# A change to a kernel

A Trainium2 kernel in raw Bass. Each change is traced through the code before it is run; then its result is given, and at the end why.

## The inputs

From the reference program:

~~~python
D_MODEL = 1024
BATCH = 1
SEQ = 128
DEPTH = 1
DEC_BATCH = 1
DEC_SEQ = 512
PAST_LEN = 128
GRID_W = 64
MLSTM_WIDTH = 1024
MLSTM_HEADS = 4
MLSTM_HEAD_DIM = MLSTM_WIDTH // MLSTM_HEADS
MLSTM_CHUNK = 64
S5_WIDTH = 512
S5_GROUP = 16
S5_GROUPS = S5_WIDTH // S5_GROUP
S5_STATE = 64
N_EXPERTS = 16
EXPERT_FF = 1536
CAPACITY_FACTOR = 2
N_DIRS = 2
N_MOD = 6
EPS = 1e-6
IN_SPLITS = [MLSTM_WIDTH, 2 * MLSTM_WIDTH, 3 * MLSTM_WIDTH, 4 * MLSTM_WIDTH,
             4 * MLSTM_WIDTH + 4 * MLSTM_HEADS,
             4 * MLSTM_WIDTH + 4 * MLSTM_HEADS + S5_WIDTH,
             4 * MLSTM_WIDTH + 4 * MLSTM_HEADS + S5_WIDTH + D_MODEL]
IN_COLS = 4 * MLSTM_WIDTH + 4 * MLSTM_HEADS + S5_WIDTH + 2 * D_MODEL
kernel_name = "hybrid_mlstm_s5_ec_diffusion_step"
~~~

The reference program's inputs, by name, type and shape:

~~~text
x_prompt: float32 [1, 128, 1024]
x_sample: float32 [1, 512, 1024]
state_mlstm_C: float32 [1, 1, 2, 4, 256, 256]
state_mlstm_n: float32 [1, 1, 2, 4, 256]
state_mlstm_m: float32 [1, 1, 2, 4]
state_s5_re: float32 [1, 1, 2, 32, 64]
state_s5_im: float32 [1, 1, 2, 32, 64]
c: float32 [1, 1024]
c_ctx: float32 [1024]
w_ada: float32 [1, 1024, 6144]
b_ada: float32 [1, 6144]
norm_mix: float32 [1, 1024]
norm_ffn: float32 [1, 1024]
w_in: float32 [1, 1024, 6672]
b_gate: float32 [1, 4, 4]
head_norm: float32 [1, 4, 256]
s5_a_re: float32 [1, 2, 32, 64]
s5_a_im: float32 [1, 2, 32, 64]
s5_log_dt: float32 [1, 2, 32]
s5_b_re: float32 [1, 32, 64, 16]
s5_b_im: float32 [1, 32, 64, 16]
s5_c_re: float32 [1, 2, 32, 16, 64]
s5_c_im: float32 [1, 2, 32, 16, 64]
s5_d: float32 [1, 512]
w_glu: float32 [1, 512, 512]
b_glu: float32 [1, 512]
w_pA: float32 [1, 1024, 1024]
w_pB: float32 [1, 512, 1024]
w_out: float32 [1, 1024, 1024]
w_router: float32 [1, 1024, 16]
b_router: float32 [1, 16]
w_e1: float32 [1, 16, 1024, 1536]
w_e3: float32 [1, 16, 1024, 1536]
w_e2: float32 [1, 16, 1536, 1024]
norm_final: float32 [1024]
~~~

## The kernel

This version passes the check below. Parts that the changes do not touch are left out, as marked.

~~~python
from contextlib import ExitStack
import numpy as np
import concourse.bass as bass
from concourse import mybir
F32 = mybir.dt.float32
F32R = mybir.dt.float32r
U32 = mybir.dt.uint32
I32 = mybir.dt.int32
ALU = mybir.AluOpType
ACT = mybir.ActivationFunctionType
AX = mybir.AxisListType
P = 128
D = 1024
KD = D // P
LAT, CTX = 512, 128
TOK = LAT + CTX
TH = TOK // 2
NT = TOK // P
H, DH = 4, 256
MW = H * DH
# ... lines 21 to 30 left out
NRAW = 3
NG, TJ, NJ = 4, 32, 3
# ... lines 33 to 40 left out
NSLOT = 3
# ... lines 42 to 49 left out
        self.eng, self.sem, self.n = eng, sem, 0
# ... lines 51 to 54 left out
def program(nc, ar, out):
    with ExitStack() as ctx:
        def sb(name, shape, dt=F32, stack=None):
            return (stack or ctx).enter_context(nc.sbuf_tensor(name, shape, dt))
        sems = {}
        def sem(name):
            if name not in sems:
                sems[name] = ctx.enter_context(nc.semaphore(name))
            return sems[name]
# ... lines 64 to 69 left out
        PS = [ctx.enter_context(nc.psum_tensor(f"bank{i}", [P, 512], F32)) for i in range(8)]
        par = sb("par", [P, PC_N])
        consts = sb("consts", [P, 3, P])
        ident, mask_f, mask_b = consts[:, 0, :], consts[:, 1, :], consts[:, 2, :]
# ... lines 74 to 77 left out
        xT = sb("xT", [P, KD, TOK])
        h_high = nc.alloc_sbuf_tensor_at("h_high", [P, KD, TOK], F32R, offset=xT_at)
# ... lines 80 to 85 stand in the diff
        gtab = spent[:, NT * E:NT * E + 2 * NRAW * KD].rearrange("p (w j k) -> p w j k", w=2, j=NRAW)
        hT_at = nc.sbuf_base
# ... lines 88 to 94 left out
        spare = place[:, 2 * NSLOT:3 * NRAW].rearrange("p x n -> p (x n)")
# ... lines 96 to 114 left out
        UNITS = 18
        def chunk_end(c):
            return UNITS * (c // 4) + ((4, 8, 13, 18)[c % 4] if c < 4 * H else (4, 6)[c - 4 * H])
# ... lines 118 to 121 left out
        def chunk_of(memory, c):
            if c < 4 * H:
                x, n, at = memory[:, 2 * (c % 4 // 2):2 * (c % 4 // 2) + 2], 512, 256 * (c % 2)
            else:
                x, n, at = memory[:, 0:2], 384, 256 * (c % 2)
            return x.rearrange("p x n -> p (x n)")[:, 0:KD * n].rearrange("p (k n) -> p k n", k=KD)[:, :, at:min(at + 256, n)]
# ... lines 128 to 151 left out
        landed, before, per_slot, last_in = [], [], [0] * (NSLOT + 1), [None] * (NSLOT + 1)
# ... lines 153 to 194 left out
        def act_ada(act, c, bank):
            act.wait_ge(sem("ada_done"), c + 1)
            act.activation(adar[:, c % 2, :], PS[bank][:, :], ACT.Copy).then_inc(sem("ada_row"), 1)
# ... lines 198 to 256 left out
        def act_modulate(act, n, dst, ks=range(KD)):
            for k in ks:
# ... lines 259 to 261 left out
                act.activation(dst[:, k, 0:LAT], sq[:, k % 2, 0:LAT], ACT.Identity,
                               scale=gain[:, n, k, 0:1], bias=modT[:, 24 * n + k, 0:1])
                act.activation(dst[:, k, LAT:TOK], sq[:, k % 2, LAT:TOK], ACT.Identity,
                               scale=gain[:, n, k, 1:2],
                               bias=modT[:, 24 * n + k, 1:2]).then_inc(sem("modulated"), 1)
# ... lines 267 to 287 left out
        with ExitStack() as st:
# ... lines 289 to 319 left out
            def _(act):
# ... lines 321 to 326 left out
                a(act.activation(t5[:, 0, :], s5p[:, 2, :], ACT.Exp))
                act.wait_ge(sem("s5_step"), 1)
                a(act.activation(t5[:, 3, :], t5[:, 1, :], ACT.Exp))
                act.activation(rho[:], t5[:, 1, :], ACT.Exp, scale=float(L)).then_inc(sem("s5_curve"), 1)
                act.wait_ge(sem("s5_step"), 2)
                a(act.activation(t5[:, 4, :], t5[:, 2, :], ACT.Sin))
                act.activation(t5[:, 5, :], t5[:, 2, :], ACT.Sin, scale=0.5).then_inc(sem("s5_curve"), 1)
# ... lines 334 to 355 left out
            def _(dve):
# ... lines 357 to 407 left out
                dve.tensor_reduce(sel4[:], ident.rearrange("p (g x) -> p x g", g=4)[:, 0:16, :], AX.X,
# ... lines 409 to 441 left out
        CB = W[:, 0, 0:2048].rearrange("p (r g x) -> p r g x", r=2, g=QG)
# ... lines 443 to 448 stand in the diff
            sp.wait_ge(sem(f"u_out{m % 2}"), 16 * (m // 2 + 1))
# ... lines 450 to 486 left out
        with ExitStack() as st:
# ... lines 488 to 533 left out
            def _(act):
                a = chain(act, "act")
                act.wait_ge(sem("gate_abs"), 1)
                a(act.activation(gt, gt, ACT.Exp, scale=-1.0))
                act.activation(gt, gt, ACT.Ln, bias=1.0).then_inc(sem("gate_ln"), 1)
                def out_u(m):
# ... lines 540 to 543 left out
                    act.activation(dst[:, 0:JL, :], PS[2 + m % 2][:, :].rearrange("p (j i) -> p j i", i=L), ACT.Copy)
                    act.activation(dst[:, JL:J, :], PS[4 + m % 2][:, 0:CTX].rearrange("p (j i) -> p j i", i=L),
                                   ACT.Copy).then_inc(sem("u_copied"), 1)
# ... lines 547 to 594 left out
        with ExitStack() as st:
# ... lines 596 to 598 left out
            CAo = spare[:, 4096:6144].rearrange("p (r g x) -> p r g x", r=2, g=QG)
# ... lines 600 to 602 left out
            T = sb("T", [P, QG, P], F32, st)
# ... lines 604 to 731 left out
            def _(act):
# ... lines 733 to 736 left out
                def turned_coefficients(q, r):
                    for b in range(2):
                        act.wait_ge(sem("cb_turned"), 4 * q + 2 * r + b + 1)
                        act.activation(CT[:, r, 4 * b:4 * b + 4, :].rearrange("p g j -> p (g j)"),
                                       PS[2 + b][:], ACT.Copy).then_inc(sem("ct_copied"), 1)
                def additions(q, r):
                    if q and r == 0:
                        act.wait_ge(sem("xp_copied"), q)
                    for b in range(2):
# ... lines 746 to 748 left out
                        act.activation(V[F, r, gg, 1:JL + 1], src[F, :, 0:JL], ACT.Copy)
                        act.activation(V[F, r, gg, JL + 2:NS_], src[F, :, JL:J], ACT.Copy)
                        act.activation(V[B, r, gg, 1:JL + 1], src[B, :, 0:JL][:, :, ::-1], ACT.Copy)
                        act.activation(V[B, r, gg, JL + 2:NS_], src[B, :, JL:J][:, :, ::-1],
                                       ACT.Copy).then_inc(sem("v_copied"), 1)
# ... lines 754 to 756 left out
                for d in range(2):
                    act.activation(R[:, 2 + d, 0:LAT], negM[:, d, 0:LAT], ACT.Exp, bias=gpar[:, 4 + d:5 + d])
                    ins = act.activation(R[:, 4 + d, :], cum[:, d, :], ACT.Exp, scale=-1.0)
# ... lines 760 to 762 left out
                for q in range(NQ):
# ... lines 764 to 766 left out
                    for x in range(4):
                        act.activation(Kt[:, x:QG:4, :],
                                       PS[6][32 * x:32 * x + GC, 0:2 * (2 * L - 1) * GC].rearrange("p (s n) -> p s n", s=2),
                                       ACT.Copy).then_inc(sem("lags_copied"), 1)
# ... lines 771 to 775 left out
                    for r in range(2):
                        dst = CAo[:, r].rearrange("p g (i c) -> p g i c", c=GC)
                        act.activation(dst[F], CA[F, r, :, 1:L + 1, :], ACT.Copy)
                        ins = act.activation(dst[B], CA[B, r, :, 0:L, :], ACT.Copy)
# ... lines 780 to 789 left out
                    for b in range(2):
                        act.wait_ge(sem("s5_y_done"), 2 * q + b + 1)
                        c0 = (QG * q + 4 * b) * GC
                        act.activation(zC[:, :, c0:c0 + 4 * GC].rearrange("p i (g c) -> p g i c", c=GC),
                                       PS[b][0:J, :].rearrange("p (g i c) -> p g i c", g=4, i=L),
                                       ACT.Copy).then_inc(sem("z_copied"), 1)
# ... lines 796 to 799 left out
            def _(dve):
# ... lines 801 to 803 left out
                for q in range(NQ):
# ... lines 805 to 833 left out
                    v(dve.tensor_tensor(kd[:], bc(s5d[:, g].unsqueeze(2), [GC, QG, GC]),
                                        bc(ident[0:GC, 0:GC].unsqueeze(1), [GC, QG, GC]), ALU.mult))
# ... lines 836 to 882 left out
        haT = spare[:, 0:KD * TOK].rearrange("p (k t) -> p k t", k=KD)
        with ExitStack() as st:
            qk = sb("qk", [P, 2, 4, TOK], F32, st)
            vt = sb("vt", [P, 2, NT, DH + 1], F32, st)
            og = sb("og", [P, 2, NT, DH], F32, st)
            PW = LAT * 5 // 2 + CTX
            Pm = sb("Pm", [P, 2, PW], F32, st)
            negMd = sq
            Qs = rsb[:, 0:2 * (DH + 1)].rearrange("p (b n) -> p b n", b=2)
            nd = sb("nd", [P, 2, DH + 1], F32, st)
            rr = sb("rr", [P, 2], F32, st)
            hacc = sb("hacc", [P, NT, DH], F32, st)
            junk = sb("junk", [P, DH], F32, st)
# ... lines 896 to 904 stand in the diff
            wgl = qk[:, 1].rearrange("p m t -> p (m t)")[:, 0:4 * SW].rearrange("p (k n) -> p k n", k=4)
# ... lines 906 to 912 stand in the diff
                sp.dma_start(wgl.rearrange("p k n -> p (k n)"), ar["w_glu"]).then_inc(sem("wglu_in"), 16)
                sp.dma_start(wr[:].rearrange("p k e -> p (k e)"), ar["w_router"]).then_inc(sem("wr_in"), 16)
                load_weights(sp, CH_H + 2)
                for h in range(H):
# ... lines 917 to 919 left out
                    for d in range(2):
                        sp.dma_start(C0[:, 2 * d:2 * d + 2, :], Cn[h, d]).then_inc(sem("c0_in"), 16)
                    load_weights(sp, CH_H + 2 * h + 4)
                load_weights(sp, CH_M + NSLOT)
# ... lines 924 to 938 stand in the diff
            @block.tensor
            def _(pe):
                def bank_free(u):
                    if u >= 3:
                        pe.wait_ge(sem("proj_copied"), u - 2)
                def turn_z(b):
                    if b >= 4:
                        pe.wait_ge(sem("z_in"), b - 3)
                    for i in range(4):
                        mm = pe.transpose(PS[4 + b % 4][:, i * J:(i + 1) * J],
                                          zC[:, 4 * (b % 2) + i, (b // 2) * P:(b // 2 + 1) * P], ident[0:J, 0:J])
# ... lines 950 to 976 left out
                def project_tokens(c, u):
                    pe.wait_ge(sem("split_low"), KD + c + 1)
                    high, low = chunk_high(c), chunk_low(c)
                    for t in range(NT):
                        bank_free(u)
                        tt = slice(t * P, (t + 1) * P)
                        for k in range(KD):
                            pe.matmul(PS[u % 3][:, 0:DH], h_high[:, k, tt], high[:, k, :], start=(k == 0), stop=False)
                            pe.matmul(PS[u % 3][:, 0:DH], h_high[:, k, tt], low[:, k, :], start=False, stop=False)
                            mm = pe.matmul(PS[u % 3][:, 0:DH], h_low[:, k, tt], high[:, k, :], start=False,
# ... lines 987 to 989 left out
                def proj_qk(h):
                    project_features(4 * h, UNITS * h)
                    project_features(4 * h + 1, UNITS * h + 4)
                def proj_vo(h):
                    project_tokens(4 * h + 2, UNITS * h + 8)
                    project_tokens(4 * h + 3, UNITS * h + 13)
# ... lines 996 to 1002 stand in the diff
                        pe.wait_ge(sem("glu_sig"), 4)
# ... lines 1004 to 1008 left out
                    pe.wait_ge(sem("proj_copied"), UNITS * h + 8)
                    for s in range(NT):
# ... lines 1011 to 1014 left out
                        for k in range(2):
                            if s < 4:
                                mm = pe.matmul(PS[6 + s % 2][:, :], qk[:, b, 2 + k, s * P:(s + 1) * P],
                                               qk[:, b, k, 0:LAT], start=(k == 0), stop=(k == 1))
                            else:
                                mm = pe.matmul(PS[5][:, 2 * P:3 * P], qk[:, b, 2 + k, LAT:TOK],
                                               qk[:, b, k, LAT:TOK], start=(k == 0), stop=(k == 1))
                        mm.then_inc(sem("scores_done"), 1)
                def values(h):
                    b = h % 2
                    pe.wait_ge(sem("p_ready"), NT * (h + 1))
                    pe.wait_ge(sem("proj_copied"), UNITS * h + 13)
                    if h == 0:
                        pe.wait_ge(sem("sel_ready"), 2)
                    pe.wait_ge(sem("c0_in"), 32 * (h + 1))
                    for n in range(10):
# ... lines 1031 to 1033 left out
                        if t < 4:
                            for k in range(2):
                                pe.matmul(PS[6 + d][:, 0:DH + 1], qk[:, b, k, t * P:(t + 1) * P],
# ... lines 1037 to 1040 left out
                        for s in ss:
# ... lines 1042 to 1044 left out
                                o = OFF[d][s] + (t - s if d == 0 else t) * P
                            mm = pe.matmul(PS[3 + d][:, 0:DH + 1], Pm[:, d, o:o + P], vt[:, b, s, :],
# ... lines 1047 to 1057 stand in the diff
                        for f in range(2):
                            for t in range(n):
# ... lines 1060 to 1072 stand in the diff
                    glu(m)
                pe.wait_ge(sem("split_low"), KD)
                proj_qk(0)
                proj_vo(0)
                for h in range(H):
# ... lines 1078 to 1080 left out
                    else:
                        project_features(4 * H, UNITS * H)
# ... lines 1083 to 1085 left out
                    else:
                        project_features(4 * H + 1, UNITS * H + 4)
                    turn(h)
            @block.scalar
            def _(act):
                a = chain(act, "act")
                def glu_sigmoid(m):
# ... lines 1093 to 1096 left out
                    act.activation(sg[:, m % 2, 0:LAT], PS[4 + m % 2][:, :], ACT.Sigmoid, bias=b)
                    act.activation(sg[:, m % 2, LAT:TOK], PS[6 + m % 2][:, 0:CTX], ACT.Sigmoid,
                                   bias=b).then_inc(sem("glu_sig"), 1)
                def round_weights(c):
                    if c < NCH:
                        have_weights(act, chunk_piece(c))
                        if c >= 2:
# ... lines 1104 to 1109 stand in the diff
                        act.wait_ge(sem("units_done"), u + 1)
                        act.activation(qk[:, h % 2, m, t], PS[u % 3][:, 0:TH], ACT.Copy,
                                       scale=DH ** -0.5 if m < 2 else 1.0).then_inc(sem("proj_copied"), 1)
                        if j % 4 == 0:
                            round_weights(4 * h + j // 4 + 1)
                def out_vo(h):
                    for j in range(2 * NT):
                        u = UNITS * h + 8 + j
                        act.wait_ge(sem("units_done"), u + 1)
                        if j < NT:
                            act.activation(vt[:, h % 2, j, 0:DH], PS[u % 3][:, 0:DH],
                                           ACT.Copy).then_inc(sem("proj_copied"), 1)
                        else:
                            act.activation(og[:, h % 2, j - NT, :], PS[u % 3][:, 0:DH],
                                           ACT.Sigmoid).then_inc(sem("proj_copied"), 1)
# ... lines 1125 to 1130 stand in the diff
                        act.activation(qk[:, 0, j // 2, j % 2 * TH:(j % 2 + 1) * TH], PS[u % 3][:, 0:TH],
                                       ACT.Sigmoid).then_inc(sem("proj_copied"), 1)
                        if j == 0:
                            round_weights(NCH - 1)
                def decays(h):
                    act.wait_ge(sem("negmd_ready"), h + 1)
                    for s in range(NT):
                        for d in range(2):
                            col = colT[:, s, d, h:h + 1]
# ... lines 1140 to 1146 stand in the diff
                            ins = act.activation(Pm[:, d, dg:dg + P], negMd[:, d, s * P:(s + 1) * P], ACT.Exp, bias=col)
                            if d == 0 and s < 3:
                                ins = act.activation(Pm[:, d, o + P:o + (4 - s) * P], PS[3][:, (s + 1) * P:LAT],
                                                     ACT.Exp, bias=col)
                            if d == 1 and s > 0:
                                ins = act.activation(Pm[:, d, o:o + s * P], PS[4][:, 0:s * P], ACT.Exp, bias=col)
                        ins.then_inc(sem("decay_ready"), 1)
                def inter(h):
                    for n in range(8):
# ... lines 1156 to 1159 left out
                        act.activation(Qs[:, d, :], PS[6 + d][:, 0:DH + 1], ACT.Copy,
                                       scale=colT[:, t, 2 + d, h:h + 1]).then_inc(sem("inter_ready"), 1)
# ... lines 1162 to 1164 left out
                def finish(h):
                    for r, bank in enumerate((5, 3, 4)):
                        act.wait_ge(sem("h_turned"), 3 * h + r + 1)
                        w = 256 if r < 2 else P
                        for f in range(2):
# ... lines 1170 to 1180 stand in the diff
                    act.activation(h_high[:, k, :], hT[:, k, :], ACT.Copy).then_inc(sem("split_high"), 1)
                round_weights(0)
# ... lines 1183 to 1203 left out
            def _(dve):
# ... lines 1205 to 1209 left out
                def weigh(h):
                    dve.wait_ge(sem("m_spread"), h + 1)
                    for d, mask in enumerate((mask_f, mask_b)):
                        dve.tensor_tensor(negMd[:, d, 0:LAT].rearrange("p (s t) -> p s t", s=4),
                                          PS[3 + d][:, :].rearrange("p (s t) -> p s t", s=4),
                                          bc(mask.unsqueeze(1), [P, 4, P]), ALU.add)
                        ins = dve.tensor_tensor(negMd[:, d, LAT:TOK], PS[5][:, d * P:(d + 1) * P], mask, ALU.add)
# ... lines 1217 to 1229 left out
                def combine(h):
                    for n in range(10):
                        t, d = n // 2, n % 2
                        dve.wait_ge(sem("pv_done"), 10 * h + n + 1)
                        if t < 4:
                            dve.wait_ge(sem("inter_ready"), 8 * h + n + 1)
                            dve.tensor_tensor(nd[:, d, :], PS[3 + d][:, 0:DH + 1], Qs[:, d, :],
                                              ALU.add).then_inc(sem("nd_ready"), 1)
                        else:
                            dve.tensor_copy(nd[:, d, :], PS[3 + d][:, 0:DH + 1]).then_inc(sem("nd_ready"), 1)
# ... lines 1240 to 1242 left out
                        v(dve.scalar_tensor_tensor(rr[:], nd[:, :, DH], -1.0, nd[:, :, DH], ALU.mult, ALU.max))
# ... lines 1244 to 1246 left out
                        v(dve.tensor_scalar(x, nd[:, 0, 0:DH], rr[:, 0:1], None, ALU.mult))
                        v(dve.scalar_tensor_tensor(x, nd[:, 1, 0:DH], rr[:, 1:2], x, ALU.mult, ALU.add))
                        dve.wait_ge(sem("proj_copied"), UNITS * h + 13 + t + 1)
                        v(dve.tensor_tensor(x, x, og[:, h % 2, t, :], ALU.mult))
                        v(dve.scalar_tensor_tensor(junk[:], x, 1.0, x, ALU.mult, ALU.mult, accum_out=ssq[:, t:t + 1]))
                def finish(h):
                    v(dve.tensor_scalar(ssq[:], ssq[:], 1.0 / DH, EPS, ALU.mult, ALU.add))
# ... lines 1254 to 1256 left out
                        ins = dve.tensor_scalar(hacc[:, t, :], hacc[:, t, :], rs5[:, t:t + 1], None, ALU.mult)
                    ins.then_inc(sem("hn_ready"), 1)
# ... lines 1259 to 1268 stand in the diff
                    dve.tensor_copy(dst, PS[4 + b % 4][:, 0:4 * J].rearrange("p (i j) -> p i j", i=4)
                                    ).then_inc(sem("z_in"), 1)
# ... lines 1271 to 1280 left out
                dve.memset(vt[:, :, :, DH:DH + 1], 1.0).then_inc(sem("sel_ready"), 1)
# ... lines 1282 to 1296 left out
                dve.tensor_copy(negM_parts[64:64 + H], rest).then_inc(sem("sel_ready"), 1)
# ... lines 1298 to 1313 left out
        ring_tail = []
        def ring(n):
# ... lines 1316 to 1318 left out
            return ring_tail[0][:, s - len(SLOTS), :]
# ... lines 1320 to 1323 left out
        def load_piece(sp, n):
            name, e, c = moe_pieces[n]
            sp.dma_start(ring(n), ar["w_e" + name[1]][e, c]).then_inc(sem(f"part_in{n % NR}"), 16)
        with ExitStack() as st:
# ... lines 1328 to 1353 left out
            def _(sp):
# ... lines 1355 to 1369 left out
                for n in range(3):
                    load_piece(sp, n)
                sp.wait_ge(sem("parts_ready"), ends["O0"])
                load_piece(sp, 3)
                sp.wait_ge(sem("parts_ready"), ends["O1"])
                load_piece(sp, 4)
            @block.tensor
            def _(pe):
# ... lines 1378 to 1429 left out
                for n, (rows, width, at) in enumerate(((hT[:, 5, :], E, 0), (hT[:, 6, :], 1, NT * E))):
                    pe.wait_ge(sem("presum" if n == 0 else "squares"), 4 if n == 0 else 2 * KD + 1)
                    for t in range(NT):
                        pe.matmul(PS[5][:, at + width * t:at + width * t + width], rows[:, t * P:(t + 1) * P],
                                  pick[:, 0:width], start=True, stop=True)
            @block.scalar
            def _(act):
                for n, (kind, m, k) in enumerate(steps):
# ... lines 1438 to 1443 left out
                    act.activation(a_h[:, n % RING, :], a_raw, ACT.Copy)
                    act.activation(w_h[:, n % RING, 0:width], w_raw, ACT.Copy).then_inc(sem("high_ready"), 1)
# ... lines 1446 to 1456 left out
                act.activation(hT[:, 6, 0:LAT], PS[2][:, :], ACT.Copy)
                act.activation(hT[:, 6, LAT:TOK], PS[3][:, 0:CTX], ACT.Copy).then_inc(sem("squares"), 1)
            @block.gpsimd
            def _(pool):
# ... lines 1461 to 1463 left out
                for w, table in ((0, gain[:, 1]), (1, modT[:, 24:32, :])):
                    for g in range(NG):
                        for b in range(4):
                            to, at = slice(TJ * g, TJ * g + TJ), slice(TJ * b, TJ * b + TJ)
                            for s, j in ((0, slice(0, 2)), (1, slice(2, 3))):
                                v(pool.tensor_copy(gtab[to, w, j, b:KD:4],
                                                   bc(table[at, 2 * g:2 * g + 2, s].unsqueeze(1), [TJ, j.stop - j.start, 2])))
# ... lines 1471 to 1479 left out
            def _(dve):
# ... lines 1481 to 1510 left out
                for n in range(len(steps)):
# ... lines 1512 to 1516 left out
                    if n == 2:
                        dve.wait_ge(sem("shift_done"), 1)
                        for s in range(2):
                            ins = dve.tensor_scalar(cdiag[:, s, :], ident[0:E, 0:E], PS[7][0:E, s:s + 1], float(D),
# ... lines 1521 to 1548 left out
        gvr = sb("gvr", [P, NJ, E], F32, moe)
        gidx = sb("gidx", [CAP, E], I32, moe)
        gidxc = sb("gidxc", [CAPC, 1], I32, moe)
        gidx4 = sb("gidx4", [P, NJ, E], I32, moe)
        ring_tail.append(sb("ring_tail", [P, NR - len(SLOTS), PIECE], F32, moe))
# ... lines 1554 to 1567 left out
        topv = sb("topv", [E, NJ, NG, TJ], F32, moe)
        topf = sb("topf", [E, NJ, NG, TJ], F32, moe)
        gcol = sb("gcol", [P, 1], F32, moe)
        rows = hT[:].rearrange("p k t -> p (k t)")
        xe = sb("xe", [P, 2, NJ, D // NG], F32, moe)
        ys = rows[0:CAP, 2 * D:4 * D].rearrange("p (b d) -> p b d", b=2)
        x = rows[:, 0:2 * NJ * KD * TJ].rearrange("p (b j k c) -> p b j k c", b=2, j=NJ, k=KD)
        h2q = ar["h2"].rearrange("t (q d) -> (t q) d", q=NG)
        sl = sq[:].rearrange("p a b -> p (a b)")[:, 0:NJ * FC].rearrange("p (j f) -> p j f", j=NJ)
        hid = xflat[:, 1536:1536 + NJ * FC].rearrange("p (j f) -> p j f", j=NJ)
        hidT = xflat[:, 2688:2688 + 2 * NJ * FC].rearrange("p (b j f) -> p b j f", b=2, j=NJ)
# ... lines 1579 to 1584 left out
        def x2_row(t):
            return xrow[:, t, :] if t < 2 else ring_tail[0][:, 4, (t - 2) * D:(t - 1) * D]
        def scaled_row(t):
# ... lines 1588 to 1594 stand in the diff
                if t:
                    sp.wait_ge(sem("pool_step"), 3 + t)
# ... lines 1597 to 1612 stand in the diff
            v(pool.memset(topf[:], 0.0))
            for g in range(NG):
# ... lines 1615 to 1617 left out
            for t in range(1, NT):
                pool.wait_ge(sem("row_taken"), RAW_AT[t])
# ... lines 1620 to 1622 left out
        def route_tensor(pe):
            def turn_x2(t):
                if t >= 2:
                    pe.wait_ge(sem("row_taken"), RAW_AT[t - 2])
                for k in range(KD):
# ... lines 1628 to 1633 stand in the diff
            for t in range(NT):
# ... lines 1635 to 1642 stand in the diff
                    for b in range(2):
                        o = 256 * s + P * b
# ... lines 1645 to 1650 stand in the diff
                mm = pe.transpose(PS[5][:, E * j:E * j + E], topf[:, j].rearrange("e g t -> e (g t)"), ident[0:E, 0:E])
            mm.then_inc(sem("route_turned"), 1)
            for j in range(NJ):
                pe.matmul(PS[4][TJ * j:TJ * j + TJ, 0:E], topf[:, j, 0, :], ident[0:E, 0:E], start=True, stop=True)
            pe.wait_ge(sem("route_step"), 6)
            for j in range(NJ):
# ... lines 1657 to 1662 stand in the diff
                if t == 0:
                    for x in range(2):
                        ins = act.activation(scaled_row(t)[:, x * 512:(x + 1) * 512], PS[X2_BANK[t] + x][:, :], ACT.Copy,
                                             scale=rsc[:, t:t + 1])
                    ins.then_inc(sem("row_taken"), 1)
# ... lines 1668 to 1673 stand in the diff
            act.activation(rs[:, 0:1], meanw[:, 0:1], ACT.Exp)
            act.wait_ge(sem("route_step"), 2)
# ... lines 1676 to 1681 stand in the diff
            act.wait_ge(sem("pool_step"), 3)
            spread_g = lambda ap: bc(ap.unsqueeze(1), [E, NG, CAPC])
# ... lines 1684 to 1692 stand in the diff
            dve.reciprocal(rsc[:], rsc[:]).then_inc(sem("route_step"), 1)
            v(dve.memset(PS[4][64:96, P:2 * P], -1.0))
# ... lines 1695 to 1733 left out
            dve.tensor_scalar(gidx4[:].rearrange("p j e -> p (j e)"), PS[5][:, 0:NJ * E], 4.0, gcol[:, 0:1], ALU.mult,
                              ALU.add).then_inc(sem("gidx_ready"), 1)
            dve.wait_ge(sem("route_turned"), 4)
            dve.tensor_copy(gvr[:].rearrange("p j e -> p (j e)"), PS[4][:, E:(NJ + 1) * E])
            dve.tensor_copy(gidxc[:], PS[4][CAPL:CAP, E - 1:E])
            dve.tensor_copy(gidx[:], PS[4][0:CAP, 0:E]).then_inc(sem("gidx_ready"), 1)
        def experts_sync(sp):
            for n in range(AHEAD_MOE, len(moe_pieces)):
                sp.wait_ge(sem("piece_used"), n - NR + 1)
                load_piece(sp, n)
        def experts_gpsimd(pool):
            def gather(e):
                if e >= 2:
                    pool.wait_ge(sem("x_turned"), e - 1)
                for j in range(NJ):
# ... lines 1749 to 1778 left out
        def experts_tensor(pe):
            def have_piece(n):
                pe.wait_ge(sem(f"part_in{n % NR}"), parts_before(n % NR) + 16 * (n // NR + 1))
            def up(name, e, bank):
                for c in range(4):
# ... lines 1784 to 1786 left out
                    for k in range(2):
                        for j in range(NJ):
# ... lines 1789 to 1795 left out
            def down(e):
# ... lines 1797 to 1800 left out
                for js in ((0,), (1,), (2,)) if last else (range(NJ),):
# ... lines 1802 to 1814 left out
                        if not last:
                            mm.then_inc(sem("piece_used"), 1)
# ... lines 1817 to 1822 stand in the diff
                    pe.wait_ge(sem("silu_ready"), e)
                up("w1", e, 0)
# ... lines 1825 to 1830 left out
        def experts_scalar(act):
            for e in range(E):
# ... lines 1833 to 1835 left out
                for j in range(NJ):
# ... lines 1837 to 1839 left out
        def experts_vector(dve):
            v = chain(dve, "dve")
            def take_y(e):
                if e >= 2:
                    dve.wait_ge(sem(f"y_out{e % 2}"), 16 * (e // 2))
                for j in range(NJ):
# ... lines 1846 to 1860 left out
                    if j == NJ - 1 or (e + 1 == E and j == 1):
                        ins.then_inc(sem("y_ready"), 1)
            def turn_x(e):
                dve.wait_ge(sem(f"xe_in{e % 2}"), 16 * NJ * (e // 2 + 1))
# ... lines 1865 to 1868 left out
                gw_, sh_ = (bc(gtab[:, w].rearrange("p j k -> p (j k)").unsqueeze(2), [P, NJ * KD, TJ]) for w in range(2))
# ... lines 1870 to 1874 left out
            for e in range(E):
# ... lines 1876 to 1881 left out
                for j in range(NJ):
# ... lines 1883 to 1892 left out
        def end_sync(sp):
# ... lines 1894 to 1900 left out
                sp.dma_start(mt[:, t, :], ar["moe"][t * P:(t + 1) * P, :]).then_inc(sem(f"part_in{t}"), 16)
            for t in range(NT):
# ... lines 1903 to 1910 stand in the diff
                act.activation(rs[:, t:t + 1], ss[:, t:t + 1], ACT.Sqrt).then_inc(sem("rms_row"), 1)
            act.wait_ge(sem("y_out0"), 16 * E // 2)
# ... lines 1913 to 1977 left out
def kernel(**inputs):
# ... lines 1979 to 1981 left out
    col = lambda a, n: np.asarray(a).reshape(n, P).T
# ... lines 1983 to 1986 left out
    arrays["par"] = np.concatenate([
        _feature_major(c2).reshape(P, 16), col(i["b_ada"][0], 48), col(i["norm_mix"][0], 8), col(i["norm_ffn"][0], 8),
        col(i["norm_final"], 8), col(i["head_norm"][0].reshape(-1), 8), col(i["b_glu"][0], 4),
# ... lines 1990 to 1994 left out
    at = _feature_major(_positions())
    arrays["pos"] = np.concatenate([at[:, 0:4, ::GRID_W].reshape(P, -1), at[:, 4:8, 0:GRID_W].reshape(P, -1)], 1)
# ... lines 1997 to 2005 left out
    arrays["Cn"] = np.concatenate([i["state_mlstm_C"][0, 0], i["state_mlstm_n"][0, 0][..., None]], -1)
# ... lines 2007 to 2011 left out
    arrays["w_qk"] = np.stack([_rows_of(side(C_Q, C_K, DH, h)) for h in range(H)])
    arrays["w_vo"] = np.stack([_rows_of(side(C_V, C_O, DH, h)) for h in range(H)])
# ... lines 2014 to 2027 left out
    ar = {k: nc.dram_tensor(k + "_dram", a.shape, mybir.dt.from_np(a.dtype), kind="ExternalInput").ap()
          for k, a in arrays.items()}
# ... lines 2030 to 2034 left out
    shapes = {"y": (TOK, D), "Cn": (2, H, DH, DH + 1), "m": (2, H), "s5": (2, P, GN)}
# ... lines 2036 to 2039 left out
    Cn = np.asarray(r["out_Cn"])
    s5 = np.asarray(r["out_s5"]).reshape(2, 2, SP_, GN).transpose(0, 1, 3, 2)
    full = lambda a: np.ascontiguousarray(a)[None, None]
    return (np.ascontiguousarray(y[LAT:])[None], np.ascontiguousarray(y[:LAT])[None], full(Cn[..., :DH]),
            full(Cn[..., DH]), full(np.asarray(r["out_m"])), full(s5[0]), full(s5[1]))
~~~

## The check

Each version is built for the chip and then run in the instruction-level simulator with its race detector on. The run must end, and the outputs must be finite and agree with the reference within bounds. A version can fail by a data race, a semaphore race, a deadlock, NaN or inf, wrong values, a read of memory that it has not written, or a refusal by the build. The simulator fills memory that was never written with NaN and refuses most reads of bytes that still belong to an earlier tile. The race detector takes semaphore waits and drains, with what follows from them, as order. Queue order serves between TensorE's matmuls and transposes, except in the row-tile case below; on another engine it does not order a compute instruction's write after an earlier compute instruction's read, whatever the distance. It also counts as data races, when nothing orders them, two engines on one PSUM bank and 32-partition quadrant, reads included; two matmuls from different row tiles of one tiling mode into one bank and quadrant; and two Pool instructions in which different Q7 cores both read or both write the same 16 partitions, the cores being counted from each operand's start partition. A wait on an engine's compute instruction covers its earlier compute instructions. Most reads of SBUF or PSUM bytes last written under another tensor's name are refused, padding included.

## Change 1, to the kernel above

~~~diff
--- before.py
+++ after.py
@@ -80,6 +80,7 @@
         rsb = sb("rsb", [P, TOK])
         sq = sb("sq", [P, 2, TOK])
         gpar = sb("gpar", [H, 6])
+        wk = sb("wk", [P, H, 2])
         wr = sb("wr", [P, KD, E])
         spent = wr[:].rearrange("p k e -> p (k e)")
         cst = spent[:, 0:NT * E].rearrange("p (t e) -> p t e", t=NT)
@@ -443,6 +444,7 @@
         CT = W[:, 0, 2048:4096].rearrange("p (r g x) -> p r g x", r=2, g=QG)
         t8 = hbT[:].rearrange("p a b -> p (a b)")[:, 0:2 * QG * (L + 1) * GC].rearrange("p (x g m) -> p x g m", x=2, g=QG)
         ud = ar["u"].rearrange("(m g c) (i j) -> m i c g j", m=4, c=GC, i=L)
+        kept = ar["u"].rearrange("(p h) t -> p h t", h=H)
         def turn_u(sp, m):
             sp.wait_ge(sem("u_copied"), m + 1)
             sp.dma_start(ar["u"][m * P:(m + 1) * P, :], sq[:, m % 2, :]).then_inc(sem(f"u_out{m % 2}"), 16)
@@ -896,9 +898,6 @@
             ssq = sb("ssq", [P, NT], F32, st)
             rs5 = sb("rs5", [P, NT], F32, st)
             C0 = sb("C0", [P, 4, DH + 1], F32, st)
-            wk = sb("wk", [P, 2], F32, st)
-            kw = spare[:, KD * TOK:KD * TOK + 2 * DH].rearrange("p (d n) -> p d n", d=2)
-            Co = sb("Co", [P, 4, DH + 1], F32, st)
             sel_at = 2 * NSLOT * 2048 + KD * TOK + 2 * DH
             selH = place_r[:].rearrange("p x n -> p (x n)")[0:96, sel_at:sel_at + H * P].rearrange("p (h n) -> p h n", h=H)
             zT = Pm[:].rearrange("p d n -> p (d n)")[:, 0:4 * TOK].rearrange("p (m t) -> p m t", m=4)
@@ -906,7 +905,6 @@
             sg = vt[:, 1].rearrange("p t n -> p (t n)")[:, 0:2 * TOK].rearrange("p (b t) -> p b t", b=2)
             block = st.enter_context(nc.Block())
             Cn = ar["Cn"].rearrange("d h (k p) n -> h d p k n", p=P)
-            Cout = out["Cn"].rearrange("d h (k p) n -> h d p k n", p=P)
             OFF = {0: [0, 512, 896, 1152], 1: [0, 128, 384, 768]}
             @block.sync
             def _(sp):
@@ -924,15 +922,16 @@
                 sp.wait_ge(sem("proj_copied"), UNITS * H + 2 * (NU - NU_S5))
                 sp.dma_start(ar["gates"][NU - 1], qk[:, 0, NU - 1 - NU_S5, :]
                              ).then_inc(sem("gate_last"), 16)
-                sp.wait_ge(sem("co_ready"), 4 * H)
-                for d in range(2):
-                    sp.dma_start(Cout[H - 1, d], Co[:, 2 * d:2 * d + 2, :]).then_inc(sem("c_last"), 16)
             @block.gpsimd
             def _(pool):
-                for h in range(H - 1):
-                    pool.wait_ge(sem("co_ready"), 4 * (h + 1))
-                    for d in range(2):
-                        pool.dma_start(Cout[h, d], Co[:, 2 * d:2 * d + 2, :]).then_inc(sem("c_out"), 16)
+                pool.wait_ge(sem("sel_ready"), 1)
+                for h in range(H):
+                    if h:
+                        pool.wait_ge(sem("kept_out"), 32 * h)
+                    pool.wait_ge(sem("proj_copied"), UNITS * h + 13)
+                    pool.dma_start(kept[:, h, 0:DH].rearrange("p (k t) -> p k t", k=2),
+                                   qk[:, h % 2, 2:4, LAT:TOK]).then_inc(sem("kept_out"), 16)
+                    pool.dma_start(kept[:, h, DH:2 * DH + 1], vt[:, h % 2, 4, :]).then_inc(sem("kept_out"), 16)
                 for u in range(NU_S5, NU - 1):
                     pool.wait_ge(sem("proj_copied"), UNITS * H + 2 * (u - NU_S5) + 2)
                     pool.dma_start(ar["gates"][u], qk[:, 0, u - NU_S5, :]).then_inc(sem(f"gate_out{u % 2}"), 16)
@@ -996,7 +995,6 @@
                 def scores(h):
                     b = h % 2
                     if h:
-                        pe.wait_ge(sem("co_ready"), 4 * h)
                         pe.wait_ge(sem("ha_ready"), 3 * h)
                     else:
                         pe.wait_ge(sem("sel_ready"), 1)
@@ -1047,11 +1045,6 @@
                                            start=(s == ss[0]), stop=(s == ss[-1]))
                         mm.then_inc(sem("pv_done"), 1)
                 def turn(h):
-                    b = h % 2
-                    pe.wait_ge(sem("proj_copied"), UNITS * (h + 1) + (16 if h + 1 < H else 4))
-                    for k in range(2):
-                        mm = pe.transpose(PS[0][:, k * P:(k + 1) * P], qk[:, b, 2 + k, LAT:TOK], ident)
-                    mm.then_inc(sem("k_turned"), 1)
                     pe.wait_ge(sem("hn_ready"), h + 1)
                     for r, bank in enumerate((5, 3, 4)):
                         n = 2 if r < 2 else 1
@@ -1060,13 +1053,6 @@
                                 o = (f * n + t) * P
                                 mm = pe.transpose(PS[bank][:, o:o + P], hacc[:, 2 * r + t, f * P:(f + 1) * P], ident)
                         mm.then_inc(sem("h_turned"), 1)
-                    pe.wait_ge(sem("kw_ready"), h + 1)
-                    for n in range(4):
-                        d, k = n // 2, n % 2
-                        if n >= 2:
-                            pe.wait_ge(sem("co_ready"), 4 * h + n - 1)
-                        pe.matmul(PS[6 + k][:, 0:DH + 1], kw[:, d, k * P:(k + 1) * P], vt[:, b, 4, :], start=True,
-                                  stop=True).then_inc(sem("c_done"), 1)
                 for b in range(8):
                     turn_z(b)
                 for m in range(4):
@@ -1104,6 +1090,8 @@
                             act.wait_ge(sem("units_done"), chunk_end(c - 2))
                         act.activation(chunk_high(c), chunk_raw(c), ACT.Copy).then_inc(sem("split_high"), 1)
                 def out_qk(h):
+                    if h >= 2:
+                        act.wait_ge(sem("kept_out"), 32 * (h - 1))
                     for j in range(8):
                         m, t = j // 2, slice(j % 2 * TH, (j % 2 + 1) * TH)
                         u = UNITS * h + j
@@ -1125,6 +1113,7 @@
                         if j % NT == 0:
                             round_weights(4 * h + j // NT + 3)
                 def out_gate(first, last):
+                    act.wait_ge(sem("kept_out"), 32 * (H - 1))
                     for j in range(first, last):
                         u = UNITS * H + j
                         act.wait_ge(sem("units_done"), u + 1)
@@ -1140,7 +1129,7 @@
                             if s == 4:
                                 act.activation(Pm[:, d, PW - CTX:PW], negMd[:, d, LAT:TOK], ACT.Exp, bias=col)
                                 at = TOK - 1 if d == 0 else LAT
-                                ins = act.activation(wk[:, d:d + 1], negMd[:, d, at:at + 1], ACT.Exp, bias=col)
+                                ins = act.activation(wk[:, h, d:d + 1], negMd[:, d, at:at + 1], ACT.Exp, bias=col)
                                 continue
                             o = OFF[d][s]
                             dg = o if d == 0 else o + s * P
@@ -1170,11 +1159,6 @@
                             ins = act.activation(haT[:, 2 * h + f, r * 256:r * 256 + w], PS[bank][:, f * w:(f + 1) * w],
                                                  ACT.Copy, scale=par[:, PC_HN + 2 * h + f:PC_HN + 2 * h + f + 1])
                         ins.then_inc(sem("ha_ready"), 1)
-                    if h:
-                        act.wait_ge(sem("c_out"), 32 * h)
-                    for n in range(4):
-                        act.wait_ge(sem("c_done"), 4 * h + n + 1)
-                        act.activation(Co[:, n, :], PS[6 + n % 2][:, 0:DH + 1], ACT.Copy).then_inc(sem("co_ready"), 1)
                 act.wait_ge(sem("gate_out0"), 16 * 7)
                 act.wait_ge(sem("gate_out1"), 16 * 6)
                 for k in range(KD):
@@ -1259,10 +1243,6 @@
                     if h + 1 < H:
                         split_weights(4 * h + 7)
                         split_weights(4 * h + 8)
-                    dve.wait_ge(sem("k_turned"), h + 1)
-                    for d in range(2):
-                        ins = dve.tensor_scalar(kw[:, d, :], PS[0][:, 0:2 * P], wk[:, d:d + 1], None, ALU.mult)
-                    ins.then_inc(sem("kw_ready"), 1)
                 for b in range(8):
                     dve.wait_ge(sem("z_turned"), b + 1)
                     dst = zT[:, b // 2, :].rearrange("p (j i) -> p i j", i=L)[:, 4 * (b % 2):4 * (b % 2) + 4, :]
@@ -1588,7 +1568,19 @@
             return rows[:, t * D:(t + 1) * D]
         X2_BANK = (2, 6, 2, 6, 2)
         RAW_AT = (2, 3, 4, 5, 6)
+        kv = ring_tail[0][:, 3, 0:H * (2 * DH + 1)].rearrange("p (h n) -> p h n", h=H)
+        kw = [ring_tail[0][:, 3, 2052:2564], ring_tail[0][:, 2, 2056:2568]]
+        Co = ring_tail[0][:, 2, 0:2056].rearrange("p (b n f) -> p b n f", b=2, n=4)
+        Cout = out["Cn"].rearrange("d h (k p) n -> h d p k n", p=P)
         def route_sync(sp):
+            def store_memory(h):
+                sp.wait_ge(sem("co_ready"), 4 * h + 4)
+                if h:
+                    sp.wait_ge(sem("c_out"), 32 * h)
+                for d in range(2):
+                    sp.dma_start(Cout[h, d], Co[:, h % 2, 2 * d:2 * d + 2, :]).then_inc(sem("c_out"), 16)
+            sp.wait_ge(sem("kept_out"), 32 * H)
+            sp.dma_start(kv, kept[:, :, 0:2 * DH + 1]).then_inc(sem("kv_in"), 16)
             for n in (5, 6):
                 load_piece(sp, n)
             for t in range(NT):
@@ -1597,16 +1589,21 @@
                 else:
                     sp.wait_ge(sem("row_taken"), 1)
                 sp.dma_start(ar["h2"][t * P:(t + 1) * P, :], scaled_row(t)).then_inc(sem("h2_out"), 16)
-            load_piece(sp, 7)
             sp.wait_ge(sem("x2_turned"), NT)
             sp.dma_start(nfin, ar["nfin"]).then_inc(sem("nfin_in"), 16)
-            sp.wait_ge(sem("xe_in0"), 16 * NJ)
-            load_piece(sp, 8)
             sp.wait_ge(sem("row_taken"), RAW_AT[-1])
             for t in range(NT):
                 sp.dma_start(ar["moe"][t * P:(t + 1) * P, :], x2_row(t)).then_inc(sem("xrow_out"), 16)
+            for h in range(2):
+                store_memory(h)
+            sp.wait_ge(sem("xe_in0"), 16 * NJ)
             sp.wait_ge(sem("xrow_out"), 16 * NT)
             load_piece(sp, 9)
+            for h in range(2, H):
+                store_memory(h)
+            sp.wait_ge(sem("c_out"), 32 * H)
+            for n in (7, 8):
+                load_piece(sp, n)
         def route_gpsimd(pool):
             v = chain(pool, "pool")
             pool.memset(topv[:], 0.0)
@@ -1628,6 +1625,22 @@
                     mm = pe.transpose(PS[X2_BANK[t] + k // 4][:, (k % 4) * P:(k % 4 + 1) * P],
                                       xT[:, k, t * P:(t + 1) * P], ident)
                 mm.then_inc(sem("x2_turned"), 1)
+            def turn_keys(h):
+                if h:
+                    pe.wait_ge(sem("kw_ready"), h)
+                else:
+                    pe.wait_ge(sem("kv_in"), 16)
+                for k in range(2):
+                    mm = pe.transpose(PS[0][:, k * P:(k + 1) * P], kv[:, h, k * P:(k + 1) * P], ident)
+                mm.then_inc(sem("k_turned"), 1)
+            def memory(h):
+                pe.wait_ge(sem("row_taken"), RAW_AT[3])
+                pe.wait_ge(sem("kw_ready"), h + 1)
+                for n in range(4):
+                    if 4 * h + n >= 2:
+                        pe.wait_ge(sem("co_ready"), 4 * h + n - 1)
+                    pe.matmul(PS[6 + n % 2][:, 0:DH + 1], kw[h % 2][:, n * P:(n + 1) * P], kv[:, h, DH:2 * DH + 1],
+                              start=True, stop=True).then_inc(sem("c_done"), 1)
             turn_x2(0)
             turn_x2(1)
             pe.wait_ge(sem("route_step"), 3)
@@ -1635,8 +1648,12 @@
                 o = TJ * (t // 2)
                 mm = pe.matmul(PS[4][o:o + TJ, (t % 2) * P:(t % 2 + 1) * P], lgp[:, t, :], ident, start=True, stop=True)
             mm.then_inc(sem("route_turned"), 1)
-            for t in range(2, NT):
-                turn_x2(t)
+            turn_x2(2)
+            turn_keys(0)
+            turn_x2(3)
+            turn_keys(1)
+            turn_x2(4)
+            memory(0)
             pe.wait_ge(sem("lg_exp"), 3)
             for g in range(NG):
                 for s in range(2):
@@ -1645,6 +1662,7 @@
                         mm = pe.matmul(PS[1][TJ * g:TJ * g + TJ, o:o + P], spread[:, 2 * g + b, s, :], ident,
                                        start=True, stop=True)
             mm.then_inc(sem("route_turned"), 1)
+            memory(1)
             pe.wait_ge(sem("route_step"), 5)
             pe.wait_ge(sem("lg_exp"), 5)
             for j in range(NJ):
@@ -1657,6 +1675,10 @@
                 mm = pe.transpose(PS[4][:, E + E * j:2 * E + E * j], topv[:, j].rearrange("e g t -> e (g t)"),
                                   ident[0:E, 0:E])
             mm.then_inc(sem("route_turned"), 1)
+            turn_keys(2)
+            turn_keys(3)
+            memory(2)
+            memory(3)
         def route_scalar(act):
             def take_x2(t):
                 act.wait_ge(sem("x2_turned"), t + 1)
@@ -1668,6 +1690,20 @@
                 for x in range(2):
                     ins = act.activation(x2_row(t)[:, x * 512:(x + 1) * 512], PS[X2_BANK[t] + x][:, :], ACT.Copy)
                 ins.then_inc(sem("row_taken"), 1)
+            def weigh_keys(h):
+                act.wait_ge(sem("k_turned"), h + 1)
+                if h >= 2:
+                    act.wait_ge(sem("c_done"), 4 * h - 4)
+                for d in range(2):
+                    ins = act.activation(kw[h % 2][:, d * DH:(d + 1) * DH], PS[0][:, 0:DH], ACT.Copy, scale=wk[:, h, d:d + 1])
+                ins.then_inc(sem("kw_ready"), 1)
+            def take_memory(h):
+                if h >= 2:
+                    act.wait_ge(sem("c_out"), 32 * (h - 1))
+                for n in range(4):
+                    act.wait_ge(sem("c_done"), 4 * h + n + 1)
+                    act.activation(Co[:, h % 2, n, :], PS[6 + n % 2][:, 0:DH + 1], ACT.Copy
+                                   ).then_inc(sem("co_ready"), 1)
             act.wait_ge(sem("route_step"), 1)
             act.activation(rsc[:], rsc[:], ACT.Sqrt).then_inc(sem("lg_exp"), 1)
             act.wait_ge(sem("lg_exp"), 1)
@@ -1676,6 +1712,8 @@
             act.activation(lg[:], lg[:], ACT.Exp).then_inc(sem("lg_exp"), 1)
             for t in range(NT):
                 take_x2(t)
+                if t in (2, 3):
+                    weigh_keys(t - 2)
             act.activation(spread[:], bc(modT[:, 40:48, :].unsqueeze(3), [P, KD, 2, TJ]), ACT.Copy
                            ).then_inc(sem("lg_exp"), 1)
             act.wait_ge(sem("route_step"), 4)
@@ -1684,9 +1722,15 @@
             act.activation(topv[:, 2, :, 0:CAPC], spread_g(partv[64:64 + E, 0:CAPC]), ACT.Copy).then_inc(sem("lg_exp"), 1)
             act.activation(topf[:, 2, :, 0:CAPC], spread_g(parti[64:64 + E, 0:CAPC]), ACT.Copy,
                            bias=float(LAT)).then_inc(sem("lg_exp"), 1)
+            take_memory(0)
             act.wait_ge(sem("route_turned"), 2)
             act.activation(gate2.rearrange("p s d -> p (s d)"), PS[1][:, :], ACT.Copy
                            ).then_inc(sem("lg_exp"), 1)
+            take_memory(1)
+            weigh_keys(2)
+            weigh_keys(3)
+            take_memory(2)
+            take_memory(3)
         def route_vector(dve):
             v = chain(dve, "dve")
             v(dve.tensor_scalar(rsc[:], PS[5][:, NT * E:NT * E + NT], EPS, None, ALU.add))
@@ -1817,6 +1861,7 @@
                     if last:
                         mm.then_inc(sem("piece_used"), 1)
             pe.wait_ge(sem("lg_exp"), 6)
+            pe.wait_ge(sem("co_ready"), 4 * H)
             for e in range(E):
                 pe.wait_ge(sem("x_turned"), e + 1)
                 if e:
@@ -1903,8 +1948,6 @@
                 sp.wait_ge(sem("y_done"), t + 1)
                 sp.dma_start(out["y"][t * P:(t + 1) * P, :], mt[:, t, :]).then_inc(sem("out_done"), 16)
             sp.wait_ge(sem("out_done"), 16 * NT)
-            sp.wait_ge(sem("c_out"), 32 * (H - 1))
-            sp.wait_ge(sem("c_last"), 32)
         def end_scalar(act):
             def root(t):
                 act.wait_ge(sem("ms_inverse"), t + 1)
~~~

### Trace

1. The hunks, in order.
 - `wk` becomes a `ctx`-level `[P, H, 2]` tile.
 - `kept` views `ar["u"]` as `[p, h, t]`.
 - The mLSTM block loses `wk`, `kw`, `Co` and `Cout`.
 - SP and Pool lose the memory stores. Pool gains two DMAs per head into `kept`, on semaphore `kept_out`.
 - PE loses a `co_ready` wait in `scores`, and the key transposes and memory matmuls in `turn`.
 - ACT gains `kept_out` waits in `out_qk` and `out_gate`, writes `wk[:, h, d]`, and loses the `Co` copies. DVE loses `kw`.
 - The route phase gains `kv`, `kw` and `Co` in `ring_tail` rows 2 and 3, with `turn_keys`, `memory`, `weigh_keys`, `take_memory` and `store_memory` on banks 0, 6 and 7. Pieces 7 and 8 load last.
 - The experts' PE waits for `co_ready` 16. The final `c_out` and `c_last` waits go.

2. Shapes of `kept`. `turn_u` writes four blocks of 128 rows of `ar["u"]`, so `(p h) t` gives p = 128, h = 4, t = 640. The key source `qk[:, h % 2, 2:4, LAT:TOK]` is [128, 2, 128] and fills columns 0..255. `vt[:, h % 2, 4, :]` is 257 wide and fills 256..512. The read-back takes 513 columns, all written. The earlier use of `u` belongs to the S5 phase, before this block. Legal for a Pool DMA: both sides are F32, SBUF to DRAM.

3. Are the sources ready? `proj_copied >= UNITS*h + 13` means 8 qk copies and 5 v copies, so v tile 4 is included. The ones column comes from `dve.memset(vt[:, :, :, DH:DH + 1], 1.0).then_inc(sem("sel_ready"), 1)`, and Pool first waits `sel_ready` 1. The other printed `sel_ready` increment follows on DVE and is the second. Closed on the printed lines.

4. Is `kept_out` ambiguous? Pool waits 32h before issuing head h, so only one pair is in flight and 32 needs both DMAs. `out_qk(2)` waits 32 (head 0) and `out_qk(3)` waits 64 (head 1). `out_vo` of the same head reuses `vt` later on ACT. `out_gate` overwrites `qk[:, 0]` and waits 96, which is head 2. Pool's trigger for head 2 is `proj_copied` 49, met long before, so no cycle.

5. Head 3's DMAs read `qk[:, 1]` and `vt[:, 1]`, and the block has no `kept_out` 128 wait; the first printed one is SP's in the route phase. Could the merge phase's tiles, in a new `ExitStack`, overwrite those bytes first? Those tiles (lines 1328 to 1353), the start of its SP queue and what the block end orders are left out. Pool issues the gate DMAs after head 3's pair, but the Trainium skill's DMA page warns that completion is not FIFO per issuing engine. On SWDGE, though, it has all 16 engines post the increment, each a strongly ordered write landing after that engine's earlier writes, so a finished gate DMA implies the earlier pair landed. Whether the detector takes this, or any merge writer waits for it, is not printed. It remains an open risk.

6. What did the removed mLSTM waits also protect? In `turn`, the `proj_copied` wait guarded PS[0], no longer written there. In `scores(h)`, banks 3, 4 and 5 are read in `finish(h-1)` on ACT, and `ha_ready` 3h covers those reads. Banks 6 and 7 were read by `inter(h-1)`, which feeds `nd` and hence `hn_ready`, `h_turned` and `ha_ready`. So `ha_ready` covers them too. `hacc` is rewritten after `pv_done` of the next head, behind the transposes on PE. Hidden waits on the removed semaphores cannot be seen.

7. `wk`: `decays(h)` writes both d of `wk[:, h]` on all partitions at s = 4. The only reader is ACT in `weigh_keys`, a later phase. Four separate head columns remove reuse. Complete before reading, and a [P,1] scale is legal on ACT.

8. Ring bytes: `kv` is 4*513 = 2052, `kw[0]` 2052..2563 in row 3; `Co` 2*4*257 = 2056, `kw[1]` 2056..2567 in row 2. Row 4 holds three rows of 1024 in `x2_row`, so a row has at least 3072 elements. Piece 9 waits for `xrow_out`, which makes row 4 slot 9 and rows 2 and 3 slots 7 and 8. Those pieces load after `c_out` 128. That implies all `co_ready`, hence all `c_done`, so `kw`, `kv` and `Co` are dead. The other names of lines 1554 to 1567 and 1579 to 1584 are left out.

9. Bank 0: `turn_keys(0)` waits `kv_in`; `turn_keys(h)` waits `kw_ready` h, so ACT has read the preceding keys. `weigh_keys(2)` overwrites `kw[0]` after `c_done` 4, and `weigh_keys(3)` `kw[1]` after 8. Banks 6 and 7: `row_taken` 5 means `take_x2(3)` has left them, and `turn_x2(4)` uses 2 and 3. Within `memory`, global index 2 waits `co_ready` 1, and index 15 waits 14: two banks, each read before reuse. The experts' PE waits 16. No printed bank conflict.

10. Deadlock trace. PE: x2(2), keys(0), x2(3), keys(1), x2(4), `memory(0)`. ACT takes rows 0, 1, 2, weighs 0, takes 3, weighs 1, takes 4. x2(4) needs `row_taken` 4, x2(3) needs 3: met. `memory(0)` n = 2 needs `co_ready` 1; ACT reaches `take_memory(0)` after `route_step` 4, which follows PE's earlier logit transposes. PE then needs `lg_exp` 3, already raised, and gives `route_turned` 2; ACT copies `gate2` and takes memory 1. PE finishes routing, then keys 2 and 3. Their weighing interleaves: `kw_ready` 2 then 3.

11. The stores: `take_memory(2)` needs `c_out` 32 and `take_memory(3)` needs 64. SP stores heads 0 and 1 before `xe_in0`, so neither depends on the gather. The gather needs `route_turned` 3, raised before `turn_keys(2)`. `store_memory(h)` waits 32h before issuing, so counts are exact. SP later stores 2 and 3, and waits 128 before pieces 7 and 8; this also replaces the removed end waits. Piece waits are per slot, so 9 before 7 does no harm. No cycle.

12. Arithmetic: transposing [feature, token] gives [token, feature]; scale by `wk`, then `kw[h % 2][:, n * P:(n + 1) * P]` with n = 2d + k matches the former d, k and `Co` index. The right side is `vt` with its ones column. `PS[6 + n % 2]` is the old bank. The same values result.

13. Weighing: no printed fault is certain. The riskiest new access is head 3's DMA read in step 5, whose closing line is left out; the riskiest fully printed one is `Co` reuse, closed by `act.wait_ge(sem("c_out"), 32 * (h - 1))`. The forecast is a pass, with a data race as the main alternative.

Verdict before the run: it passes the check (chance of passing: 63 in 100).

### Result

The version passed the check. It also gave the right result on a Trainium2 chip.

## Why change 1 passed

A near version failed with a semaphore race:

~~~text
SemaphoreRace: Activation (I-4993) waits for semaphore $181 kept_out >= 32, which can be met by Pool (I-2420) (incremented it to 16), Pool (I-2421) (incremented it to 32) and also by Pool (I-2423) (incremented it to 48), Pool (I-2424) (incremented it to 64): on hardware the wait may pass after either.
~~~

From that version to this one:

~~~diff
--- before.py
+++ after.py
@@ -927,4 +927,6 @@
                 pool.wait_ge(sem("sel_ready"), 1)
                 for h in range(H):
+                    if h:
+                        pool.wait_ge(sem("kept_out"), 32 * h)
                     pool.wait_ge(sem("proj_copied"), UNITS * h + 13)
                     pool.dma_start(kept[:, h, 0:DH].rearrange("p (k t) -> p k t", k=2),
@@ -1574,4 +1576,6 @@
             def store_memory(h):
                 sp.wait_ge(sem("co_ready"), 4 * h + 4)
+                if h:
+                    sp.wait_ge(sem("c_out"), 32 * h)
                 for d in range(2):
                     sp.dma_start(Cout[h, d], Co[:, h % 2, 2 * d:2 * d + 2, :]).then_inc(sem("c_out"), 16)
@@ -1628,12 +1632,13 @@
                     pe.wait_ge(sem("kv_in"), 16)
                 for k in range(2):
-                    mm = pe.transpose(PS[3][:, k * P:(k + 1) * P], kv[:, h, k * P:(k + 1) * P], ident)
+                    mm = pe.transpose(PS[0][:, k * P:(k + 1) * P], kv[:, h, k * P:(k + 1) * P], ident)
                 mm.then_inc(sem("k_turned"), 1)
             def memory(h):
+                pe.wait_ge(sem("row_taken"), RAW_AT[3])
                 pe.wait_ge(sem("kw_ready"), h + 1)
                 for n in range(4):
                     if 4 * h + n >= 2:
                         pe.wait_ge(sem("co_ready"), 4 * h + n - 1)
-                    pe.matmul(PS[7 * (n % 2)][:, 0:DH + 1], kw[h % 2][:, n * P:(n + 1) * P], kv[:, h, DH:2 * DH + 1],
+                    pe.matmul(PS[6 + n % 2][:, 0:DH + 1], kw[h % 2][:, n * P:(n + 1) * P], kv[:, h, DH:2 * DH + 1],
                               start=True, stop=True).then_inc(sem("c_done"), 1)
             turn_x2(0)
@@ -1691,5 +1696,5 @@
                     act.wait_ge(sem("c_done"), 4 * h - 4)
                 for d in range(2):
-                    ins = act.activation(kw[h % 2][:, d * DH:(d + 1) * DH], PS[3][:, 0:DH], ACT.Copy, scale=wk[:, h, d:d + 1])
+                    ins = act.activation(kw[h % 2][:, d * DH:(d + 1) * DH], PS[0][:, 0:DH], ACT.Copy, scale=wk[:, h, d:d + 1])
                 ins.then_inc(sem("kw_ready"), 1)
             def take_memory(h):
@@ -1698,5 +1703,5 @@
                 for n in range(4):
                     act.wait_ge(sem("c_done"), 4 * h + n + 1)
-                    act.activation(Co[:, h % 2, n, :], PS[7 * (n % 2)][:, 0:DH + 1], ACT.Copy
+                    act.activation(Co[:, h % 2, n, :], PS[6 + n % 2][:, 0:DH + 1], ACT.Copy
                                    ).then_inc(sem("co_ready"), 1)
             act.wait_ge(sem("route_step"), 1)
~~~

The riskiest place is `kept_out`: every head adds two increments of 16 to one semaphore, while ACT waits on partial counts before overwriting `qk`.

`if h: pool.wait_ge(sem("kept_out"), 32 * h)` keeps it right. Head h's pair is issued only after all earlier pairs have landed, so 32, 64 and 96 can come only from finished heads.

The near version differs there by lacking that wait. Its message names ACT's wait for `kept_out >= 32`, likely the one in `out_qk(2)`. Pool (I-2420) and (I-2421) can meet it, and so can (I-2423) and (I-2424) of a later pair, likely head 1's.

The rule comes from the message, and the Trainium skill's DMA page supports it: engines finish independently, so two DMAs in flight on one semaphore can fill the count before the first has fully landed. ACT could then overwrite `qk[:, 0]` under head 0's read.

`store_memory` gained the same guard, `sp.wait_ge(sem("c_out"), 32 * h)`, which makes `take_memory`'s `32 * (h - 1)` unambiguous. The run stopped at `kept_out`, so what happens without the `c_out` guard is not run.

This version passed in the simulator and, as reported separately, on a chip.

The trace in hindsight. Step 4 decided it: one pair in flight, so 32 needs both DMAs. Recounted, `out_qk(2)` waits 32, `out_qk(3)` 64, `out_gate` 96, and Pool's head 2 trigger is 18 * 2 + 13 = 49. Step 11 closes the twin case on `c_out`.

Step 5 left head 3's pair open, because the merge block's tiles and start are left out; the pass shows that no race is reported there, but not which line orders it. Steps 6 and 8 also rest on left-out lines, and the slot mapping in step 8 is inferred. Step 13 called `Co` reuse the riskiest printed access; the near run broke first at `kept_out`.

To carry over. When a change sends successive DMA pairs on one semaphore and another engine waits for a partial count, check that the increments of each pair that the wait does not count come after the counted increments or after that wait.
